# A change to a kernel

A Trainium2 kernel in raw Bass. Each change is traced through the code before it is run; then its result is given, and at the end why.

## The inputs

From the reference program:

~~~python
D_MODEL = 2048
BATCH = 1
SEQ = 256
DEPTH = 1
DEC_BATCH = 8
DEC_SEQ = 4
PAST_LEN = 1024
PAGE_SIZE = 128
MIX_W = D_MODEL
ATT_W = MIX_W // 2
POOL_W = MIX_W - ATT_W
ATT_HEAD_DIM = 128
ATT_HEADS = ATT_W // ATT_HEAD_DIM
POOL_WINDOWS = (2, 4, 8, 16)
POOL_GROUP_W = POOL_W // len(POOL_WINDOWS)
POOL_HIST = max(POOL_WINDOWS) - 1
IN_W = 3 * ATT_W + ATT_HEADS + POOL_W
Q_BLOCK = 128
PEER_HEADS = 8
PEER_NKEYS = 128
PEER_EXPERTS = PEER_NKEYS * PEER_NKEYS
PEER_TOPK = 16
PEER_QDIM = 256
PEER_HALF = PEER_QDIM // 2
PEER_BLOCK = 128
NORM_EPS = 1e-6
NEG_INF = -1e30
kernel_name = 'fox_pool_peer_hybrid_step'
~~~

The reference program's inputs, by name, type and shape:

~~~text
x_prompt: float32 [1, 256, 2048]
x_sample: float32 [8, 4, 2048]
c_prompt: float32 [1, 2048]
c_sample: float32 [8, 2048]
cache_k: float32 [1, 80, 128, 8, 128]
cache_v: float32 [1, 80, 128, 8, 128]
cache_logf: float32 [1, 80, 128, 8]
state_pool: float32 [1, 8, 15, 1024]
page_table: int32 [8, 8]
w_ada: float32 [1, 2048, 12288]
b_ada: float32 [1, 12288]
g_pre_mix: float32 [1, 2048]
g_post_mix: float32 [1, 2048]
g_pre_ffn: float32 [1, 2048]
g_post_ffn: float32 [1, 2048]
w_in: float32 [1, 2048, 4104]
b_f: float32 [1, 8]
w_pool: float32 [1, 4, 256, 256]
pool_scale: float32 [1, 1024]
w_out: float32 [1, 2048, 2048]
w_peer_q: float32 [1, 2048, 2048]
peer_subkeys: float32 [1, 8, 2, 128, 128]
peer_u: float32 [1, 16384, 2048]
peer_v: float32 [1, 16384, 2048]
~~~

## The kernel

This version passes the check below. Parts that the changes do not touch are left out, as marked.

~~~python
import numpy as np
import concourse.bass as bass
from concourse import mybir
F32 = mybir.dt.float32
U32 = mybir.dt.uint32
I32 = mybir.dt.int32
ALU = mybir.AluOpType
ACT = mybir.ActivationFunctionType
AX_X = mybir.AxisListType.X
P = 128
D = 2048
KC = D // P
NP_TOK, NB, NQ = 256, 8, 4
NS_TOK = NB * NQ
NT = NP_TOK + NS_TOK
ND = NT - P
NROW = 1 + NB
HEADS, HD = 8, 128
PAGES = 8
POOL_PAGES = 80
HIST = 15
WINDOWS = (2, 4, 8, 16)
SK = 128
TOPK = 16
SLOTS = 8
EPS = 1e-6
NEG = -1e30
LOWEST = -3.0e38
C_ID, C_ONE, C_NTRI, C_NONE, C_MASK, C_SUF = 0, 128, 256, 384, 512, 768
C_NT32, C_MNEW, C_IOTA, C_RC, C_PART, C_FOLD, C_END = 896, 928, 992, 1120, 1184, 1185, 1313
R_C, R_BADA, R_G, R_PS, R_BF, R_WF, R_END = 0, 144, 240, 304, 312, 320, 448
PHASES = [("ada01", 4, "AAAAAAAA"), ("p", 2, "WAWAWAWA"), ("q", 2, "WAWAWAWA"), ("kv0", 4, "WKKWKKAA"),
          ("kv1", 4, "WKKWKKAA"), ("v", 4, "VVVVVVVV"), ("out", 4, "OAOAOAOA"), ("ada5", 2, "AAAAAAAA"),
          ("peer", 68, "DDDDGGGG")]
DENSE = 4
Q_TILES, KEYS = KC, SK
class Phase:
    def __init__(self, rounds, kinds, used0, loads, gathers):
        self.rounds, self.kinds, self.used0 = rounds, kinds, used0
        self.gathers = [k in "KVG" for k in kinds]
        self.inc = [32 if k in "KV" else 16 for k in kinds]
        self.base = [(gathers if g else loads)[r] for r, g in enumerate(self.gathers)]
def ring_plan():
    plan, used, loads, gathers = {}, 1, [0] * SLOTS, [0] * SLOTS
    for name, rounds, kinds in PHASES:
        ph = plan[name] = Phase(rounds, kinds, used, loads, gathers)
        for r in range(SLOTS):
            (gathers if ph.gathers[r] else loads)[r] += rounds * ph.inc[r]
        used += rounds
    return plan
PLAN = ring_plan()
class Order:
    def __init__(self, eng, sem):
        self.eng, self.sem, self.base, self.k = eng, sem, 0, 0
    def __call__(self, ins):
        self.k += 1
        ins.then_inc(self.sem, 1)
        self.eng.wait_ge(self.sem, self.base + self.k)
    def enter(self, i, per, first=0):
        self.start, self.per = self.base + self.k - first * per, per
        self.base, self.k = self.start + i * per, 0
    def leave(self, count):
        assert self.k == self.per, (self.k, self.per)
        self.base, self.k = self.start + count * self.per, 0
def build(nc, x_t, cst_in, prm_in, w_ada, w_in, w_out, w_pq, cache_k, cache_v, cache_f, pages_bc, pages_col,
# ... lines 66 to 69 left out
    hT = sb("hT", [P, KC, NT], F32)
    big = sb("big", [P, 48 * NT + 6656 + 3 * HEADS * HD], F32)
# ... lines 72 to 75 left out
    cst = sb("cst", [P, C_END], F32)
# ... lines 77 to 86 left out
    PS = nc.alloc_psum_tensor("PS", [P, 8, 512], F32)
    psum_flat = PS[:, :, :].rearrange("p a b -> p (a b)")
    ident, ones = cst[:, C_ID:C_ID + P], cst[:, C_ONE:C_ONE + P]
# ... lines 90 to 103 left out
    NA = 8 * (HIST + NP_TOK)
    NX = NA + 8 * NB * (HIST + NQ)
    def ext(prompt, sample):
        return (prompt.rearrange("p (c t) -> p c t", c=8), sample.rearrange("p (c b t) -> p c b t", c=8, b=NB))
# ... lines 108 to 118 left out
    PT = [work[:, 5432 + 384 * n:5432 + 384 * (n + 1)] for n in range(2)]
# ... lines 120 to 122 left out
    PnT = work[0:32, 6264:6520].rearrange("p (g m) -> p g m", g=2)
    lfrows = work[0:NS_TOK, 6520:6648]
    PTs = hF[:, 0:2048].rearrange("p (g n m) -> p g n m", g=2, n=PAGES)
    Og = work[:, 0:2048].rearrange("p (g n) -> p g n", g=2)
    W = big[:, 0:KEYS * ND].rearrange("p (n t) -> p n t", t=ND)
    skT = big[:, 9728:11776].rearrange("p (k n) -> p k n", k=KC)
    q2T = big[:, 11776:16384].rearrange("p (k t) -> p k t", k=KC)
    scr = big[:, 16384:18432]
    small = big[:, 18432:20480]
    FREE_Q, FREE_SCR = 9728 // ND, 16384 // ND
    h2n = vF[:, 0:D]
    act, gate0, gate2s = (vF[:, 2048 + n * P:2176 + n * P] for n in range(3))
    lists = vF[:, 2432:2432 + 3 * ND].rearrange("p (c t) -> p c t", c=3)
    e1d, e2d, gate1, e1s, e2s = (cst[:, C_NTRI + n * P:C_NTRI + (n + 1) * P] for n in range(5))
    v16 = small[:, 0:256].rearrange("p (k n) -> p k n", n=TOPK)
    i16 = small[:, 256:512].bitcast(U32).rearrange("p (k n) -> p k n", n=TOPK)
    i16f = small[:, 512:768].rearrange("p (k n) -> p k n", n=TOPK)
    top = small[:, 768:896].rearrange("p (h n) -> p h n", n=TOPK)
    sel, sela, selb = (small[:, 896 + n * P:1024 + n * P].bitcast(U32).rearrange("p (h n) -> p h n", n=TOPK)
                       for n in range(3))
    saf, sbf, e1t, e2t = (small[:, 1280 + n * P:1408 + n * P] for n in range(4))
    eidx = small[:, 1792:1920]
    gsum = mxs[:, 0:8]
    grec = mxs[:, 8:16]
    fss = mxs[:, 16:19]
    iota = cst[:, C_IOTA:C_IOTA + P]
    hits2 = [hT[:, 4 * n:4 * n + 4, 0:P] for n in range(2)]
    hits1 = [hT[:, 8 + 2 * n:10 + 2 * n, 0:P].rearrange("p a (c i) -> p a c i", c=2) for n in range(2)]
    spreads = [hT[:, n, P:2 * P] for n in range(3)]
    fT = hT
    def sem(name):
        return nc.alloc_semaphore(name)
    landed = [sem(f"landed{n}") for n in range(SLOTS)]
    gathered = [sem(f"gathered{n}") for n in range(SLOTS)]
    used = [sem(f"used{n}") for n in range(SLOTS)]
    emptied = [sem(f"emptied{n}") for n in range(7)]
    (x_in, cst_ready, prm_ready, pages_in, hist_ready, wpool_ready, sk_ready, out_done) = map(sem, (
        "x_in", "cst_ready", "prm_ready", "pages_in", "hist_ready", "wpool_ready", "sk_ready", "out_done"))
    dve_own = sem("dve_own")
    sq_ready, ssq_done, var_ready, std_ready = map(sem, ("sq_ready", "ssq_done", "var_ready", "std_ready"))
    sqsum_ready, h2mul_ready = sem("sqsum_ready"), sem("h2mul_ready")
    biasT_done, bias_kept, k_kept = sem("biasT_done"), sem("bias_kept"), sem("k_kept")
    ada_summed, cstage_ready = sem("ada_summed"), sem("cstage_ready")
    silu_ready, adanat_kept, adaT_done, ada_kept = map(sem, ("silu_ready", "adanat_kept", "adaT_done", "ada_kept"))
    pgidx_ready, lfg_in, lfpT_done, lfp_kept, suf_done, suf_kept = map(sem, (
        "pgidx_ready", "lfg_in", "lfpT_done", "lfp_kept", "suf_done", "suf_kept"))
    h_ready, lf_done, lfabs_ready, lfexp_ready, lfu_ready, lfln_ready, lf_ready = map(sem, (
        "h_ready", "lf_done", "lfabs_ready", "lfexp_ready", "lfu_ready", "lfln_ready", "lf_ready"))
    kv_sent, pool_sent, pstage_ready = sem("kv_sent"), sem("pool_sent"), sem("pstage_ready")
    qz_ready, new_done, newmax_ready, negmax_ready, exp_ready = map(sem, (
        "qz_ready", "new_done", "newmax_ready", "negmax_ready", "exp_ready"))
    vnT_done, vn_kept, pooled_ready, pmap_done = map(sem, ("vnT_done", "vn_kept", "pooled_ready", "pmap_done"))
    sample_done = sem("sample_done")
    vn1_kept, a1_ready, hact_ready, zT_done, z_kept = map(sem, ("vn1_kept", "a1_ready", "hact_ready", "zT_done", "z_kept"))
    s_done, smax_ready, p_exp, p_ready, pT_done, pT_kept, att_done, att_kept = map(sem, (
        "s_done", "smax_ready", "p_exp", "p_ready", "pT_done", "pT_kept", "att_done", "att_kept"))
    psT_done, psT_kept, den_ready, og_kept, oT_done, oT_kept = map(sem, (
        "psT_done", "psT_kept", "den_ready", "og_kept", "oT_done", "oT_kept"))
    x1_ready, h2_ready, h2T_done, h2n_kept = map(sem, ("x1_ready", "h2_ready", "h2T_done", "h2n_kept"))
    sc_done, sc_read, gsub_ready, gexp_ready = map(sem, ("sc_done", "sc_read", "gsub_ready", "gexp_ready"))
    uidx_ready, act_ready, gelu_ready, f_ready, fT_done, fT_kept, y_ready = map(sem, (
        "uidx_ready", "act_ready", "gelu_ready", "f_ready", "fT_done", "fT_kept", "y_ready"))
    gates_ready, lists_done, lists_kept, hits_ready, gw_done, w_ready = map(sem, (
        "gates_ready", "lists_done", "lists_kept", "hits_ready", "gw_done", "w_ready"))
    sums_ready, folded, fvar_ready, froot_ready, spread_ready, fcopy_ready, quarter_ready = map(sem, (
        "sums_ready", "folded", "fvar_ready", "froot_ready", "spread_ready", "fcopy_ready", "quarter_ready"))
    UNITS = 2 * HEADS
    OUT_FILLS = (15, 15, 6, 4)
    PEER = PLAN["peer"]
    GROUPS = ND // 4
    SCORES_AT, LISTS_AT, EXP_AT, HITS_AT = (12, 40), 82, (60, 80), (88, 4)
    def dense_slot(n):
        return n % DENSE, n // DENSE
    def gather_slot(n):
        return DENSE + n % (SLOTS - DENSE), n // (SLOTS - DENSE)
    U0, V0 = Q_TILES, Q_TILES + KEYS
    FILLS_U = (23, 23, 14)
    TILE_ROWS = (P, P, NS_TOK)
    TILE_COLS = [(0, P), (P, 2 * P), (2 * P, NT)]
    def arrived(eng, ph, r, i):
        eng.wait_ge((gathered if ph.gathers[r] else landed)[r], i * ph.inc[r] + (ph.base[r] + ph.inc[r]))
    block = nc.Block()
    blk = block.__enter__()
    @blk.sync
    def _(sp):
        for r in range(SLOTS):
            sp.sem_inc(used[r], 1)
        sp.dma_start(prm[:, :], prm_in).then_inc(prm_ready, 16)
        sp.dma_start(cst[:, :], cst_in).then_inc(cst_ready, 16)
        def stream(phase, tile_of, start=0, end=None):
            ph = PLAN[phase]
            with sp.Fori(start, end or ph.rounds) as i:
                for r in range(SLOTS):
                    if not ph.gathers[r]:
                        kind = ph.kinds[r]
                        sp.wait_ge(used[r], i + ph.used0)
                        sp.dma_start(ring[:, r, :], tile_of(kind, ph.kinds[:r].count(kind), i)).then_inc(landed[r], 16)
# ... lines 220 to 234 left out
        for b in range(2):
            sp.wait_ge(emptied[b], 1 + OUT_FILLS[b])
        sp.wait_ge(used[1], PLAN["v"].used0 + 4)
        sp.dma_start(kv_out, uT[:, 8:24, :]).then_inc(kv_sent, 16)
# ... lines 239 to 242 left out
        def stream_dense(table, first, count):
            with sp.Fori(0, count // DENSE) as i:
                for r in range(DENSE):
                    sp.wait_ge(used[r], i + (PEER.used0 + first // DENSE))
                    sp.dma_start(ring[:, r, :], table[i * DENSE + r]).then_inc(landed[r], 16)
# ... lines 248 to 286 left out
        def gather_rows(table, first, n0, n1):
            for n in range(n0, n1):
                r, i = gather_slot(first + n)
                pool.wait_ge(used[r], PEER.used0 + i)
                pool.indirect_dma_start(
                    out=ring[:, r, :], out_offset=None, in_=table,
                    in_offset=bass.IndirectOffsetOnAxis(ap=uidx[:, n:n + 1], axis=0)).then_inc(gathered[r], 16)
# ... lines 294 to 298 left out
    def _(a):
        fn = nc.scalar.activation
# ... lines 301 to 304 left out
        a.wait_ge(x_in, 16)
        fn(hT[:, :, :], xT[:, :, :], ACT.Square).then_inc(sq_ready, 1)
        def root(n, c0=0, c1=NT):
            a.wait_ge(var_ready, n + 1)
            fn(rstd[:, c0:c1], rstd[:, c0:c1], ACT.Sqrt).then_inc(std_ready, 1)
        def keep_adanat(count, bank=7):
            a.wait_ge(ada_summed, count)
            fn(ada_nat[:, :], PS[:, bank, :], ACT.Copy).then_inc(adanat_kept, 1)
        keep_adanat(1)
        root(0)
# ... lines 315 to 319 left out
        a.wait_ge(zT_done, 1)
        fn(rstd[0:HEADS, :], PS[0:HEADS, 6, 0:NT], ACT.Copy).then_inc(z_kept, 1)
        a.wait_ge(lfabs_ready, 1)
        fn(lfs[:, 1], lfs[:, 1], ACT.Exp).then_inc(lfexp_ready, 1)
        a.wait_ge(lfu_ready, 1)
        fn(lfs[:, 3], lfs[:, 2], ACT.Ln).then_inc(lfln_ready, 1)
        def evacuate(phase, kind, chunk0, banks, one):
            ph = PLAN[phase]
            slots = [r for r in range(SLOTS) if ph.kinds[r] == kind]
            with a.Fori(0, ph.rounds) as i:
                for n, r in enumerate(slots):
                    a.wait_ge(used[r], i + (ph.used0 + 1))
                    bank = n % banks
                    one(i * len(slots) + (chunk0 + n), bank).then_inc(emptied[bank], 1)
        def keep_u(n, bank):
            return fn(uT[:, bass.ds(n, 1), :], PS[:, bank:bank + 1, 0:NT], ACT.Copy)
        def sampled_exp(g):
            a.wait_ge(negmax_ready, g + 1)
            fn(Pnat[:, g, :], Pnat[:, g, :], ACT.Exp, bias=mxs[:, 64 + g:65 + g],
               accum_out=mxs[:, 66 + g:67 + g]).then_inc(exp_ready, 1)
            fn(Snew[:, g, :], Snew[:, g, :], ACT.Exp, bias=mxs[:, 64 + g:65 + g],
               accum_out=mxs[:, 68 + g:69 + g]).then_inc(exp_ready, 1)
        def keep_psT(g):
            a.wait_ge(psT_done, g + 1)
            fn(PTs[:, g].rearrange("p (a b) m -> p a (b m)", a=2), PS[:, 2:4, :], ACT.Copy)
            fn(PnT[:, g, :], PS[0:32, 6, P * g:P * (g + 1)], ACT.Copy).then_inc(psT_kept, 1)
        evacuate("p", "W", 24, 4, keep_u)
        evacuate("q", "W", 0, 4, keep_u)
        keep_adanat(3)
        evacuate("kv0", "W", 8, 2, keep_u)
        for n in range(8):
            a.wait_ge(pmap_done, n + 1)
            fn(mixT[:, 8 + n, :], PS[:, n % 3, 0:NT], ACT.Copy,
               scale=prm[:, R_PS + n:R_PS + n + 1]).then_inc(emptied[n % 3], 1)
        sampled_exp(0)
        a.wait_ge(pool_sent, 16)
# ... lines 356 to 359 left out
        a.wait_ge(vnT_done, 2)
        fn(vnat[:, 1, :].rearrange("p (a b) -> p a b", a=2), PS[:, 4:6, :], ACT.Copy).then_inc(vn1_kept, 1)
        def keep_og(g):
            a.wait_ge(used[7], PLAN["v"].used0 + 2 * (g + 1))
            fn(Og[:, g, :].rearrange("p (a b) -> p a b", a=2), PS[:, 6:8, :], ACT.Copy,
               scale=mxs[:, 72 + g:73 + g]).then_inc(og_kept, 1)
        def keep_pT(h):
            a.wait_ge(pT_done, 2 * h + 2)
            if h >= 2:
                a.wait_ge(att_done, h - 1)
            fn(PT[h % 2], PS[:, 2 + h % 2, 0:384], ACT.Copy).then_inc(pT_kept, 1)
        def keep_att(h):
            a.wait_ge(att_done, h + 1)
            fn(mixT[:, h, 0:NP_TOK], PS[:, 4 + h % 2, 0:NP_TOK], ACT.Copy).then_inc(att_kept, 1)
        for u in range(UNITS + 5):
            if u < UNITS:
# ... lines 376 to 392 left out
        def keep_m(n, bank):
            keep_u(n, bank)
            return fn(uT[:, bass.ds(n + KC, 1), :], PS[:, bank:bank + 1, 0:NT], ACT.Square)
# ... lines 396 to 398 left out
        for g in range(4):
            a.wait_ge(x1_ready, g + 1)
            fn(hT[:, 4 * g:4 * g + 4, :], xT[:, 4 * g:4 * g + 4, :], ACT.Square).then_inc(sq_ready, 1)
        root(2)
        for g in range(4):
# ... lines 404 to 407 left out
        def keep_q(n, bank):
            return fn(q2T[:, n, :], PS[:, bank, 0:NT], ACT.Copy)
        for n in range(Q_TILES):
            r, i = dense_slot(n)
            bank = 5 + n % 2 if n < 4 else (n - 4) % 3
            a.wait_ge(used[r], PEER.used0 + i + 1)
            keep_q(n, bank).then_inc(emptied[bank], 1)
            if n == 1:
                a.wait_ge(h2T_done, 1)
                fn(h2n.rearrange("p (a b) -> p a b", a=4), PS[:, 0:4, :], ACT.Copy).then_inc(h2n_kept, 1)
            if n == 3:
                keep_adanat(6)
        def exp_gates(t):
            a.wait_ge(gsub_ready, t + 1)
            g = (gate0, gate1, gate2s)[t][0:TILE_ROWS[t], :]
            fn(g, g, ACT.Exp).then_inc(gexp_ready, 1)
        for n in range(KEYS):
            r, i = dense_slot(U0 + n)
            if n == EXP_AT[0]:
                exp_gates(0)
                exp_gates(1)
            if n == EXP_AT[1]:
                exp_gates(2)
            if n == FREE_Q:
                a.wait_ge(sc_done, 6)
            if n == FREE_SCR:
                a.wait_ge(lists_kept, 1)
            a.wait_ge(used[r], PEER.used0 + i + 1)
            fn(W[:, n, :], PS[:, n % 3, 0:ND], ACT.Gelu).then_inc(emptied[n % 3], 1)
        a.wait_ge(act_ready, 1)
        fn(act, act, ACT.Gelu).then_inc(gelu_ready, 1)
        r, i = dense_slot(V0 + KEYS - 1)
        a.wait_ge(used[r], PEER.used0 + i + 1)
        fn(ring[:, 0, :], psum_flat[:, 0:D], ACT.Square, accum_out=fss[:, 1:2]).then_inc(sums_ready, 1)
        fn(ring[:, 1, 0:512], PS[:, 4, :], ACT.Square, accum_out=fss[:, 2:3]).then_inc(sums_ready, 1)
        a.wait_ge(f_ready, 1)
        fn(ring[:, 2, :], h2n, ACT.Square, accum_out=fss[:, 0:1]).then_inc(sums_ready, 1)
        a.wait_ge(fvar_ready, 1)
        fn(fss, fss, ACT.Sqrt).then_inc(froot_ready, 1)
        a.wait_ge(sample_done, 1)
        fn(fT[:, :, NP_TOK:NT].rearrange("p (j c) m -> p j c m", c=4),
           PS[:, 6, :].rearrange("p (c j m) -> p j c m", c=4, j=4), ACT.Copy).then_inc(fT_kept, 1)
    @blk.tensor
    def _(pe):
        mm = nc.tensor.matmul
        fills = [0] * 7
        def ada_edge(opening, bank=7):
            for j in range(4):
                last = mm(PS[32 * j:32 * j + NROW, bank, :], mask2[:, 0:NROW], cst[:, 0:512],
                          start=opening, stop=not opening, skip_group_check=True)
            if not opening:
                last.then_inc(ada_summed, 1)
        def ada_tile(ph, r, i, c_rows, bank=7):
            arrived(pe, ph, r, i)
            for j in range(4):
                last = mm(PS[32 * j:32 * j + NROW, bank, :], c_rows, ring[:, r, 512 * j:512 * (j + 1)],
                          start=False, stop=False, skip_group_check=True)
            last.then_inc(used[r], 1)
        def turn_ada(count, bank=7):
            pe.wait_ge(adanat_kept, count)
            for c in range(4):
                last = nc.tensor.transpose(PS[:, bank, P * c:P * c + P], ada_nat[:, P * c:P * c + P], ident)
            last.then_inc(adaT_done, 1)
        def log_forget_turn():
            pe.wait_ge(lfg_in, 16)
            for h in range(HEADS):
                last = nc.tensor.transpose(PS[:, 5, 64 * h:64 * h + 64], lfg[:, P * h:P * h + P], ident[0:64, 0:64])
            last.then_inc(lfpT_done, 1)
        def log_forget_sums():
            pe.wait_ge(lfp_kept, 1)
            mm(PS[:, 5, :], suffix, lfp, start=True, stop=False)
            mm(PS[:, 5, :], ones, lfsuf, start=False, stop=True).then_inc(suf_done, 1)
        def log_forget_rows():
            pe.wait_ge(suf_kept, 1)
            for g in range(2):
                for n in range(PAGES):
                    last = nc.tensor.transpose(PS[:, (0, 2)[g] + n // 4, P * (n % 4):P * (n % 4) + P],
                                               bias[:, g, n, :], ident)
            last.then_inc(biasT_done, 1)
# ... lines 487 to 514 left out
        def chunk(ph, r, i, bank, fill, src, groups_ready=None):
            pe.wait_ge(emptied[bank], fill)
            arrived(pe, ph, r, i)
            for k in range(KC):
                if groups_ready is not None and k % 4 == 0:
                    pe.wait_ge(groups_ready, k // 4 + 1)
                last = mm(PS[:, bank, 0:NT], ring[:, r, P * k:P * (k + 1)], src[:, k, :],
                          start=(k == 0), stop=(k == KC - 1))
            last.then_inc(used[r], 1)
        def four_and_four(phase, src, staged):
            ph = PLAN[phase]
            with pe.Fori(0, ph.rounds) as i:
                for r in range(SLOTS):
                    if r % 2 == 0:
                        chunk(ph, r, i, r // 2, i + (fills[r // 2] + 1), src)
                    else:
                        if r == 1:
                            pe.wait_ge(cstage_ready, i + (staged + 1))
                        ada_tile(ph, r, i, cstage[:, r // 2, :])
            for b in range(4):
                fills[b] += ph.rounds
        def k_slots(ph, g, i, pair, r):
            for m in (r, r + 1):
                arrived(pe, ph, m, i)
            for h in range(HEADS):
                for b in range(4):
                    at = P * h + 1024 * (b % 2)
                    last = mm(PS[32 * b:32 * b + 32, 4 + pair, 0:P], qz[:, h, 4 * g + b, :],
                              ring[:, r + b // 2, at:at + P],
                              start=(h == 0), stop=(h == HEADS - 1), skip_group_check=True)
                    if h == HEADS - 1 and b % 2:
                        last.then_inc(used[r + b // 2], 1)
# ... lines 547 to 556 left out
        for g in range(2):
# ... lines 558 to 569 left out
            if g == 0:
                for b in range(2):
                    pe.wait_ge(emptied[b], fills[b] + 1)
                for gg in range(2):
                    for h in range(HEADS):
# ... lines 575 to 582 left out
                for n in range(8):
                    w, dc, bank = n // 2, n % 2, n % 3
                    pe.wait_ge(emptied[bank], fills[bank] + 1)
                    fills[bank] += 1
                    for c in range(2):
# ... lines 588 to 592 left out
        def turn_sampled_p(g):
            for n in range(PAGES):
                nc.tensor.transpose(PS[:, 2 + n // 4, P * (n % 4):P * (n % 4) + P], Pnat[:, g, P * n:P * n + P], ident)
            nc.tensor.transpose(PS[0:32, 6, P * g:P * (g + 1)], Snew[:, g, :], ident).then_inc(psT_done, 1)
        pe.wait_ge(newmax_ready, 1)
        pe.wait_ge(exp_ready, 2)
        pe.wait_ge(emptied[2], fills[2] + 1)
        turn_sampled_p(0)
        for b in range(2):
            pe.wait_ge(emptied[b], fills[b] + 1)
        pe.wait_ge(k_kept, 9)
        for t, rows in enumerate(TILE_ROWS):
# ... lines 605 to 611 left out
        def scores(u):
            h, qt = u // 2, u % 2
            mm(PS[:, qt, 0:P * (qt + 1)], uT[:, h, P * qt:P * qt + P], uT[:, 8 + h, 0:P * (qt + 1)],
               start=True, stop=False, skip_group_check=True)
            mm(PS[:, qt, 0:P * (qt + 1)], lfs[:, 5, 0, h:h + 1].broadcast_to([P, P]),
               cst[:, C_NTRI:C_NTRI + P * (qt + 1)], start=False, stop=False, skip_group_check=True)
            if qt:
                mm(PS[:, qt, P:2 * P], lfs[:, 5, 1, h:h + 1].broadcast_to([P, P]), negtri,
                   start=False, stop=False, skip_group_check=True)
            mm(PS[:, qt, P * qt:P * (qt + 1)], ident, mask2[:, P:2 * P],
               start=False, stop=True, skip_group_check=True).then_inc(s_done, 1)
        def turn_p(u):
            h, qt = u // 2, u % 2
            pe.wait_ge(p_ready, u + 1)
            if qt == 0 and h >= 2:
                pe.wait_ge(pT_kept, h - 1)
            if qt == 0:
                last = nc.tensor.transpose(PS[:, 2 + h % 2, 0:P], S_sb[u % 4][:, 0:P], ident)
            else:
                nc.tensor.transpose(PS[:, 2 + h % 2, P:2 * P], S_sb[u % 4][:, 0:P], ident)
                last = nc.tensor.transpose(PS[:, 2 + h % 2, 2 * P:3 * P], S_sb[u % 4][:, P:2 * P], ident)
            last.then_inc(pT_done, 1)
        def attend(h):
            pe.wait_ge(pT_kept, h + 1)
            if h >= 2:
                pe.wait_ge(att_kept, h - 1)
            bank = 4 + h % 2
            mm(PS[:, bank, 0:2 * P], vnat[:, 0, P * h:P * h + P], PT[h % 2][:, 0:2 * P],
               start=True, stop=False, skip_group_check=True)
            mm(PS[:, bank, P:2 * P], vnat[:, 1, P * h:P * h + P], PT[h % 2][:, 2 * P:3 * P],
               start=False, stop=True, skip_group_check=True).then_inc(att_done, 1)
# ... lines 643 to 691 left out
        pe.wait_ge(sqsum_ready, 1)
        mm(PS[:, 6, 0:NT], ones, sqsum, start=True, stop=True).then_inc(ssq_done, 1)
        turn_ada(5)
        ph = PLAN["ada5"]
# ... lines 696 to 706 left out
        def key_scores(t, h0=0, h1=HEADS):
            rows = TILE_ROWS[t]
            for k in range(2 * h0, 2 * h1):
                last = mm(PS[0:rows, 4 + k // 4, P * (k % 4):P * (k % 4) + P], q2T[:, k, P * t:P * t + rows],
                          skT[:, k, :], start=True, stop=True)
            last.then_inc(sc_done, 1)
        def keys_filled(banks):
            for b in banks:
                pe.wait_ge(emptied[b], fills[b] + 1)
        pe.wait_ge(sk_ready, 16)
        for n in range(Q_TILES):
# ... lines 718 to 743 left out
        def turn_lists():
            pe.wait_ge(gates_ready, 1)
            for c, (tile1, sample) in enumerate(((e1d, e1s), (e2d, e2s), (gate1, gate2s))):
                nc.tensor.transpose(PS[:, 3, ND * c:ND * c + P], tile1, ident)
                last = nc.tensor.transpose(PS[:, 3, ND * c + P:ND * (c + 1)], sample[0:NS_TOK, :],
                                           ident[0:NS_TOK, 0:NS_TOK])
            last.then_inc(lists_done, 1)
        def spread_gates(g):
            pe.wait_ge(hits_ready, g + 1)
            if g >= 2:
                pe.wait_ge(w_ready, g - 1)
            for q in range(4):
                last = mm(PS[:, 5 + g % 2, 64 * q:64 * q + 64], hits2[g % 2][:, q, :], hits1[g % 2][:, q // 2, q % 2, :],
                          start=True, stop=True)
            last.then_inc(gw_done, 1)
        assert tuple(fills[0:3]) == FILLS_U
        for n in range(KEYS):
            r, i = dense_slot(U0 + n)
            bank = n % 3
            if n == SCORES_AT[0]:
                pe.wait_ge(sc_read, 4)
                key_scores(1)
            if n == SCORES_AT[1]:
                pe.wait_ge(sc_read, 5)
                key_scores(2)
            if n == LISTS_AT:
                turn_lists()
            if 0 <= n - HITS_AT[0] < GROUPS:
                spread_gates(n - HITS_AT[0])
            pe.wait_ge(emptied[bank], fills[bank] + 1)
            fills[bank] += 1
            arrived(pe, PEER, r, i)
            for k in range(KC):
                last = mm(PS[:, bank, 0:ND], ring[:, r, P * k:P * (k + 1)], hT[:, k, P:NT],
                          start=(k == 0), stop=(k == KC - 1))
            last.then_inc(used[r], 1)
        keys_filled(range(3))
        pe.wait_ge(lists_kept, 1)
        pe.wait_ge(w_ready, GROUPS)
        for n in range(KEYS):
            r, i = dense_slot(V0 + n)
            if 0 <= n - HITS_AT[1] < GROUPS:
                spread_gates(GROUPS + n - HITS_AT[1])
            if n == KEYS // 2:
                pe.wait_ge(w_ready, 2 * GROUPS)
            arrived(pe, PEER, r, i)
            for j in range(4):
                mm(PS[:, j, :], W[:, n, 0:P], ring[:, r, 512 * j:512 * (j + 1)],
                   start=(n == 0), stop=(n == KEYS - 1), skip_group_check=True)
            for j in range(4):
                last = mm(PS[32 * j:32 * j + 32, 4, :], W[:, n, P:ND], ring[:, r, 512 * j:512 * (j + 1)],
                          start=(n == 0), stop=(n == KEYS - 1), skip_group_check=True)
            last.then_inc(used[r], 1)
        pe.wait_ge(sums_ready, 2)
# ... lines 798 to 814 left out
    def _(dve):
        own = Order(dve, dve_own)
        v = nc.vector
        def norm(n, c0=0, c1=NT, bank=6, meanwhile=None):
            dve.wait_ge(ssq_done, n + 1)
            v.tensor_scalar(rstd[:, c0:c1], PS[:, bank, 0:c1 - c0], 1.0 / D, EPS, ALU.mult,
                            ALU.add).then_inc(var_ready, 1)
            if meanwhile:
                meanwhile()
            dve.wait_ge(std_ready, n + 1)
            own(v.reciprocal(rstd[:, c0:c1], rstd[:, c0:c1]))
        def rows9(a, n=NQ):
            return a[:, :, 1:NROW].unsqueeze(3).broadcast_to([P, KC, NB, n])
        def by_batch(a):
            return a.rearrange("p k (b i) -> p k b i", i=NQ)
        def over_tokens(c0=0, c1=NT):
            return rstd[:, c0:c1].unsqueeze(1).broadcast_to([P, KC, c1 - c0])
        def keep_ada(count, n, bank=7):
            dve.wait_ge(adaT_done, count)
            return v.tensor_tensor(
                adaT[:, bass.ds(n * KC, KC), :].rearrange("p (j c) n -> p c j n", c=4),
                PS[:, bank, :].rearrange("p (c j n) -> p c j n", c=4, j=4)[:, :, :, 0:NROW],
                b_ada[:, bass.ds(n * KC, KC)].rearrange("p (j c) -> p c j", c=4).unsqueeze(3)
                .broadcast_to([P, 4, 4, NROW]), ALU.add).then_inc(ada_kept, 1)
        def gain(n):
            return gains[:, n, :].unsqueeze(2).broadcast_to([P, KC, NROW])
        def stage_c(phase, k0, n):
            ph = PLAN[phase]
            with dve.Fori(0, ph.rounds) as i:
                dve.wait_ge(used[7], i + ph.used0)
                v.tensor_copy(cstage[:, 0:n, :], cT[:, bass.ds(i * n + k0, n), :]).then_inc(cstage_ready, 1)
# ... lines 846 to 890 left out
        own(v.tensor_tensor(lfs[0:32, 0, 2, :], PS[0:32, 5, 16:24], bf[0:32], ALU.add))
        v.scalar_tensor_tensor(lfs[:, 1], lfs[:, 0], -1.0, lfs[:, 0], ALU.mult, ALU.min).then_inc(lfabs_ready, 1)
        dve.wait_ge(lfexp_ready, 1)
        own(v.tensor_scalar(lfs[:, 2], lfs[:, 1], 1.0, None, ALU.add))
        own(v.tensor_scalar(lfs[:, 4], lfs[:, 2], -1.0, None, ALU.add))
        own(v.tensor_tensor(lfs[:, 4], lfs[:, 1], lfs[:, 4], ALU.subtract))
        v.tensor_scalar(lfs[:, 5], lfs[:, 0], 0.0, None, ALU.min).then_inc(lfu_ready, 1)
        own(v.reciprocal(lfs[:, 1], lfs[:, 2]))
        own(v.tensor_tensor(lfs[:, 4], lfs[:, 4], lfs[:, 1], ALU.mult))
# ... lines 900 to 907 left out
        for b in range(4):
            dve.wait_ge(emptied[b], 1 + 2)
        dve.wait_ge(hist_ready, 16)
        (pa, sa) = extA
# ... lines 912 to 938 left out
        for b in range(4):
            dve.wait_ge(emptied[b], 1 + 4)
        own(v.tensor_scalar(uT[:, 0:8, :], uT[:, 0:8, :], float(HD) ** -0.5, None, ALU.mult))
        for h in range(HEADS):
# ... lines 943 to 946 left out
        for g in range(2):
            ph = PLAN[f"kv{g}"]
            with dve.Fori(0, ph.rounds) as i:
# ... lines 950 to 952 left out
                at = work[:, bass.ds(i * 256 + (3384 + 1024 * g), 256)].rearrange("p (a b) -> p a b", a=2)
                v.tensor_tensor(at, PS[:, 4:6, 0:P], at, ALU.add).then_inc(k_kept, 1)
            if g == 0:
                dve.wait_ge(new_done, 1)
# ... lines 957 to 971 left out
        def before_exp(u):
            dve.wait_ge(s_done, u + 1)
            own(v.tensor_reduce(mxs[:, 32 + u:33 + u], PS[:, u % 2, 0:P * (1 + u % 2)], AX_X, ALU.max))
            v.tensor_scalar(mxs[:, u:u + 1], mxs[:, 32 + u:33 + u], -1.0, None, ALU.mult).then_inc(smax_ready, 1)
        def after_exp(u):
            buf = S_sb[u % 4][:, 0:P * (1 + u % 2)]
            dve.wait_ge(p_exp, u + 1)
            own(v.reciprocal(mxs[:, 48 + u:49 + u], mxs[:, 16 + u:17 + u]))
            v.tensor_scalar(buf, buf, mxs[:, 48 + u:49 + u], None, ALU.mult).then_inc(p_ready, 1)
# ... lines 981 to 1002 left out
        with dve.Fori(0, ph.rounds) as i:
# ... lines 1004 to 1006 left out
            for n in range(4):
                dve.wait_ge(emptied[n], i + (OUT_FILLS[n] + 2))
                own(v.tensor_tensor(sqsum, sqsum, uF[:, bass.ds(i * (4 * NT) + (KC + n) * NT, NT)], ALU.add))
            own.leave(ph.rounds)
# ... lines 1011 to 1029 left out
        for k in range(KC):
            last = v.scalar_tensor_tensor(hT[:, k, 0:NP_TOK], xT[:, k, 0:NP_TOK], A2[:, k, 0:1],
                                          rstd[:, 0:NP_TOK], ALU.mult, ALU.mult)
            if k % 4 == 3:
                last.then_inc(h2mul_ready, 1)
        def choose(t, h0=0, h1=HEADS):
            hs, nh, ks = slice(h0, h1), h1 - h0, range(2 * h0, 2 * h1)
            n = TILE_ROWS[t]
# ... lines 1038 to 1108 left out
        def gates(t):
            n = TILE_ROWS[t]
            g3 = (gate0, gate1, gate2s)[t].rearrange("p (h n) -> p h n", n=TOPK)[0:n]
            dve.wait_ge(gexp_ready, t + 1)
            own(v.tensor_reduce(gsum[0:n], g3, AX_X, ALU.add))
            own(v.reciprocal(grec[0:n], gsum[0:n]))
            own(v.tensor_tensor(g3, g3, grec[0:n].unsqueeze(2).broadcast_to([n, HEADS, TOPK]), ALU.mult))
        def expert_products(n0, n1):
            for n in range(n0, n1):
                r, i = gather_slot(n)
                arrived(dve, PEER, r, i)
                v.scalar_tensor_tensor(ring[:, r, :], ring[:, r, :], 1.0, h2n, ALU.mult, ALU.mult,
                                       accum_out=act[:, n:n + 1]).then_inc(used[r], 1)
        def expert_sums(n0, n1):
            for n in range(n0, n1):
                r, i = gather_slot(P + n)
                arrived(dve, PEER, r, i)
                if n:
                    before, j = gather_slot(P + n - 1)
                    dve.wait_ge(used[before], PEER.used0 + j + 1)
                v.scalar_tensor_tensor(h2n, ring[:, r, :], act[:, n:n + 1], h2n, ALU.mult,
                                       ALU.add).then_inc(used[r], 1)
        def find_hits(g):
            half, t0, b = g // GROUPS, 4 * (g % GROUPS), g % 2
            if g >= 2:
                dve.wait_ge(gw_done, g - 1)
            v.tensor_tensor(hits2[b], iota.unsqueeze(1).broadcast_to([P, 4, P]),
                            lists[:, 1, t0:t0 + 4].unsqueeze(2).broadcast_to([P, 4, P]), ALU.is_equal)
            quad = hits1[b]
            own(v.tensor_tensor(quad, iota[:, 64 * half:64 * half + 64].unsqueeze(1).unsqueeze(1)
                                .broadcast_to([P, 2, 2, 64]),
                                lists[:, 0, t0:t0 + 4].rearrange("p (a c) -> p a c", a=2).unsqueeze(3)
                                .broadcast_to([P, 2, 2, 64]), ALU.is_equal))
            v.tensor_tensor(quad, quad, lists[:, 2, t0:t0 + 4].rearrange("p (a c) -> p a c", a=2).unsqueeze(3)
                            .broadcast_to([P, 2, 2, 64]), ALU.mult).then_inc(hits_ready, 1)
        def weigh(g):
            half, t0 = g // GROUPS, 4 * (g % GROUPS)
            dve.wait_ge(gw_done, g + 1)
            at = W[:, 64 * half:64 * half + 64, t0:t0 + 4]
            v.tensor_tensor(at, at, PS[:, 5 + g % 2, 0:256].rearrange("p (q i) -> p i q", q=4),
                            ALU.mult).then_inc(w_ready, 1)
        def kept_keys(count):
            for b in range(3):
                dve.wait_ge(emptied[b], 1 + FILLS_U[b] + (count - b + 2) // 3)
        def spread(step, n0, n1, parts):
            n, at = len(parts) + 1, n0
            for m in range(n):
                to = n0 + (n1 - n0) * (m + 1) // n
                if to > at:
                    step(at, to)
                at = to
                if m < n - 1:
                    next(parts[m])
        for _ in choose(0, 0, 1):
            pass
        dve.wait_ge(h2n_kept, 1)
        expert_products(0, 4)
        for _ in choose(0, 1, 2):
            pass
        keep_ada(6, 5)
        dve.wait_ge(ada_kept, 7)
        own(v.tensor_tensor(G2, G2, gain(3), ALU.mult))
        expert_products(4, 14)
        middle = choose(0, 2, 5)
        spread(expert_products, 14, 28, [middle] * 6)
        for _ in middle:
            pass
        spread(expert_products, 28, 52, [choose(0, 5, 8)] * 7)
        spread(expert_products, 52, 76, [choose(1)] * 7)
        spread(expert_products, 76, 98, [choose(2)] * 7)
        gates(0)
        gates(1)
        expert_products(98, 102)
        gates(2)
        dve.sem_inc(gates_ready, 1)
        expert_products(102, 104)
        dve.wait_ge(lists_done, 1)
        own(v.tensor_copy(lists, PS[:, 3, 0:3 * ND].rearrange("p (c t) -> p c t", c=3)))
        dve.sem_inc(lists_kept, 1)
        r, i = dense_slot(Q_TILES - 1)
        dve.wait_ge(used[r], PEER.used0 + i + 1)
        kept_keys(KEYS // 2)
        for g in range(GROUPS):
            find_hits(g)
            if 104 + g < P:
                expert_products(104 + g, 105 + g)
            if 104 + g == P - 1:
                dve.wait_ge(used[gather_slot(P - 1)[0]], PEER.used0 + gather_slot(P - 1)[1] + 1)
                dve.sem_inc(act_ready, 1)
            if g:
                weigh(g - 1)
        weigh(GROUPS - 1)
        own(v.memset(h2n, 0.0))
        dve.wait_ge(gelu_ready, 1)
        own(v.tensor_tensor(act, gate0, act, ALU.mult))
        kept_keys(KEYS)
        for g in range(GROUPS, 2 * GROUPS):
            find_hits(g)
            expert_sums(g - GROUPS, g - GROUPS + 1)
            if g > GROUPS:
                weigh(g - 1)
        weigh(2 * GROUPS - 1)
        expert_sums(GROUPS, P)
        r, i = gather_slot(2 * P - 1)
        dve.wait_ge(used[r], PEER.used0 + i + 1)
        dve.sem_inc(f_ready, 1)
        r, i = dense_slot(V0 + KEYS - 1)
        dve.wait_ge(used[r], PEER.used0 + i + 1)
        dve.wait_ge(sums_ready, 1)
        v.tensor_copy(ring[:, 3, :], psum_flat[:, 0:D]).then_inc(fcopy_ready, 1)
        dve.wait_ge(sums_ready, 2)
        v.tensor_copy(ada_nat[:, :], PS[:, 4, :]).then_inc(fcopy_ready, 1)
# ... lines 1221 to 1229 left out
        def add_tile(c0, k0, k1):
            for k in range(k0, k1):
                last = v.scalar_tensor_tensor(xT[:, k, c0:c0 + P], PS[:, k // 4, P * (k % 4):P * (k % 4) + P],
                                              G2[:, k, 0:1], xT[:, k, c0:c0 + P], ALU.mult, ALU.add)
            return last
# ... lines 1235 to 1269 left out
def kernel(x_prompt, x_sample, c_prompt, c_sample, cache_k, cache_v, cache_logf, state_pool, page_table,
# ... lines 1271 to 1274 left out
    def arr(a):
        return np.ascontiguousarray(np.asarray(a))
    def cols(a):
        return arr(a).reshape(-1, P, a.shape[1]).transpose(1, 0, 2)
    def tiles(w):
        w = arr(w)
        return arr(w.reshape(KC, P, -1, P).transpose(2, 1, 0, 3).reshape(-1, P, D))
# ... lines 1282 to 1317 left out
    args = {n: nc.dram_tensor(n, a.shape, mybir.dt.from_np(a.dtype), kind="ExternalInput").ap()
            for n, a in arrays.items()}
    args.update({n: nc.dram_tensor(n, s, F32, kind="ExternalOutput").ap() for n, s in outs.items()})
# ... lines 1321 to 1335 left out
~~~

## The check

Each version is built for the chip and then run in the instruction-level simulator with its race detector on. The run must end, and the outputs must be finite and agree with the reference within bounds. A version can fail by a data race, a semaphore race, a deadlock, NaN or inf, wrong values, a read of memory that it has not written, or a refusal by the build. The simulator fills memory that was never written with NaN and refuses most reads of bytes that still belong to an earlier tile. The race detector takes semaphore waits and drains, with what follows from them, as order. Queue order serves between TensorE's matmuls and transposes, except in the row-tile case below; on another engine it does not order a compute instruction's write after an earlier compute instruction's read, whatever the distance. It also counts as data races, when nothing orders them, two engines on one PSUM bank and 32-partition quadrant, reads included; two matmuls from different row tiles of one tiling mode into one bank and quadrant; and two Pool instructions in which different Q7 cores both read or both write the same 16 partitions, the cores being counted from each operand's start partition. A wait on an engine's compute instruction covers its earlier compute instructions. Most reads of SBUF or PSUM bytes last written under another tensor's name are refused, padding included.

## Change 1, to the kernel above

~~~diff
--- before.py
+++ after.py
@@ -129,11 +129,12 @@
     q2T = big[:, 11776:16384].rearrange("p (k t) -> p k t", k=KC)
     scr = big[:, 16384:18432]
     small = big[:, 18432:20480]
-    FREE_Q, FREE_SCR = 9728 // ND, 16384 // ND
+    FREE_Q = 9728 // ND
     h2n = vF[:, 0:D]
     act, gate0, gate2s = (vF[:, 2048 + n * P:2176 + n * P] for n in range(3))
     lists = vF[:, 2432:2432 + 3 * ND].rearrange("p (c t) -> p c t", c=3)
     e1d, e2d, gate1, e1s, e2s = (cst[:, C_NTRI + n * P:C_NTRI + (n + 1) * P] for n in range(5))
+    fresh = cst[:, C_NTRI:C_NTRI + 4 * ND].rearrange("p (n t) -> p n t", n=4)
     v16 = small[:, 0:256].rearrange("p (k n) -> p k n", n=TOPK)
     i16 = small[:, 256:512].bitcast(U32).rearrange("p (k n) -> p k n", n=TOPK)
     i16f = small[:, 512:768].rearrange("p (k n) -> p k n", n=TOPK)
@@ -147,7 +148,7 @@
     fss = mxs[:, 16:19]
     iota = cst[:, C_IOTA:C_IOTA + P]
     hits2 = [hT[:, 4 * n:4 * n + 4, 0:P] for n in range(2)]
-    hits1 = [hT[:, 8 + 2 * n:10 + 2 * n, 0:P].rearrange("p a (c i) -> p a c i", c=2) for n in range(2)]
+    hits1 = [hT[:, 8 + 4 * n:12 + 4 * n, 0:P] for n in range(2)]
     spreads = [hT[:, n, P:2 * P] for n in range(3)]
     fT = hT
     def sem(name):
@@ -184,13 +185,15 @@
         "uidx_ready", "act_ready", "gelu_ready", "f_ready", "fT_done", "fT_kept", "y_ready"))
     gates_ready, lists_done, lists_kept, hits_ready, gw_done, w_ready = map(sem, (
         "gates_ready", "lists_done", "lists_kept", "hits_ready", "gw_done", "w_ready"))
+    ones_set, fresh_used = map(sem, ("ones_set", "fresh_used"))
     sums_ready, folded, fvar_ready, froot_ready, spread_ready, fcopy_ready, quarter_ready = map(sem, (
         "sums_ready", "folded", "fvar_ready", "froot_ready", "spread_ready", "fcopy_ready", "quarter_ready"))
     UNITS = 2 * HEADS
     OUT_FILLS = (15, 15, 6, 4)
     PEER = PLAN["peer"]
     GROUPS = ND // 4
-    SCORES_AT, LISTS_AT, EXP_AT, HITS_AT = (12, 40), 82, (60, 80), (88, 4)
+    SCORES_AT, LISTS_AT, EXP_AT, HITS_AT = (12, 38), 78, (56, 75), 84
+    LATE, GELU_AT, SUMS_AT = 84, HITS_AT + 34, 35
     def dense_slot(n):
         return n % DENSE, n // DENSE
     def gather_slot(n):
@@ -430,12 +433,20 @@
                 exp_gates(2)
             if n == FREE_Q:
                 a.wait_ge(sc_done, 6)
-            if n == FREE_SCR:
+            if n == LATE:
                 a.wait_ge(lists_kept, 1)
+                fn(W[:, LATE:KEYS, :], ones[:, 0:1].unsqueeze(2).broadcast_to([P, KEYS - LATE, ND]),
+                   ACT.Copy).then_inc(ones_set, 1)
+            if n == GELU_AT:
+                a.wait_ge(act_ready, 1)
+                fn(act, act, ACT.Gelu).then_inc(gelu_ready, 1)
             a.wait_ge(used[r], PEER.used0 + i + 1)
-            fn(W[:, n, :], PS[:, n % 3, 0:ND], ACT.Gelu).then_inc(emptied[n % 3], 1)
-        a.wait_ge(act_ready, 1)
-        fn(act, act, ACT.Gelu).then_inc(gelu_ready, 1)
+            if n < LATE:
+                fn(W[:, n, :], PS[:, n % 3, 0:ND], ACT.Gelu).then_inc(emptied[n % 3], 1)
+            else:
+                if n >= LATE + 4:
+                    a.wait_ge(fresh_used, n - LATE - 3)
+                fn(fresh[:, n % 4, :], PS[:, n % 3, 0:ND], ACT.Gelu).then_inc(emptied[n % 3], 1)
         r, i = dense_slot(V0 + KEYS - 1)
         a.wait_ge(used[r], PEER.used0 + i + 1)
         fn(ring[:, 0, :], psum_flat[:, 0:D], ACT.Square, accum_out=fss[:, 1:2]).then_inc(sums_ready, 1)
@@ -753,7 +764,7 @@
             if g >= 2:
                 pe.wait_ge(w_ready, g - 1)
             for q in range(4):
-                last = mm(PS[:, 5 + g % 2, 64 * q:64 * q + 64], hits2[g % 2][:, q, :], hits1[g % 2][:, q // 2, q % 2, :],
+                last = mm(PS[:, 5 + g % 2, P * q:P * (q + 1)], hits2[g % 2][:, q, :], hits1[g % 2][:, q, :],
                           start=True, stop=True)
             last.then_inc(gw_done, 1)
         assert tuple(fills[0:3]) == FILLS_U
@@ -768,8 +779,8 @@
                 key_scores(2)
             if n == LISTS_AT:
                 turn_lists()
-            if 0 <= n - HITS_AT[0] < GROUPS:
-                spread_gates(n - HITS_AT[0])
+            if 0 <= n - HITS_AT < GROUPS:
+                spread_gates(n - HITS_AT)
             pe.wait_ge(emptied[bank], fills[bank] + 1)
             fills[bank] += 1
             arrived(pe, PEER, r, i)
@@ -782,10 +793,8 @@
         pe.wait_ge(w_ready, GROUPS)
         for n in range(KEYS):
             r, i = dense_slot(V0 + n)
-            if 0 <= n - HITS_AT[1] < GROUPS:
-                spread_gates(GROUPS + n - HITS_AT[1])
-            if n == KEYS // 2:
-                pe.wait_ge(w_ready, 2 * GROUPS)
+            if n == LATE:
+                pe.wait_ge(fresh_used, KEYS - LATE)
             arrived(pe, PEER, r, i)
             for j in range(4):
                 mm(PS[:, j, :], W[:, n, 0:P], ring[:, r, 512 * j:512 * (j + 1)],
@@ -1129,24 +1138,27 @@
                 v.scalar_tensor_tensor(h2n, ring[:, r, :], act[:, n:n + 1], h2n, ALU.mult,
                                        ALU.add).then_inc(used[r], 1)
         def find_hits(g):
-            half, t0, b = g // GROUPS, 4 * (g % GROUPS), g % 2
+            t0, b = 4 * g, g % 2
             if g >= 2:
                 dve.wait_ge(gw_done, g - 1)
             v.tensor_tensor(hits2[b], iota.unsqueeze(1).broadcast_to([P, 4, P]),
                             lists[:, 1, t0:t0 + 4].unsqueeze(2).broadcast_to([P, 4, P]), ALU.is_equal)
-            quad = hits1[b]
-            own(v.tensor_tensor(quad, iota[:, 64 * half:64 * half + 64].unsqueeze(1).unsqueeze(1)
-                                .broadcast_to([P, 2, 2, 64]),
-                                lists[:, 0, t0:t0 + 4].rearrange("p (a c) -> p a c", a=2).unsqueeze(3)
-                                .broadcast_to([P, 2, 2, 64]), ALU.is_equal))
-            v.tensor_tensor(quad, quad, lists[:, 2, t0:t0 + 4].rearrange("p (a c) -> p a c", a=2).unsqueeze(3)
-                            .broadcast_to([P, 2, 2, 64]), ALU.mult).then_inc(hits_ready, 1)
+            for q in range(4):
+                last = v.tensor_scalar(hits1[b][:, q, :], iota, lists[:, 0, t0 + q:t0 + q + 1],
+                                       lists[:, 2, t0 + q:t0 + q + 1], ALU.is_equal, ALU.mult)
+            last.then_inc(hits_ready, 1)
         def weigh(g):
-            half, t0 = g // GROUPS, 4 * (g % GROUPS)
+            t0 = 4 * g
             dve.wait_ge(gw_done, g + 1)
-            at = W[:, 64 * half:64 * half + 64, t0:t0 + 4]
-            v.tensor_tensor(at, at, PS[:, 5 + g % 2, 0:256].rearrange("p (q i) -> p i q", q=4),
+            if g:
+                dve.wait_ge(fresh_used, min(g, GROUPS - 2))
+            at = W[:, :, t0:t0 + 4]
+            v.tensor_tensor(at, at, PS[:, 5 + g % 2, :].rearrange("p (q i) -> p i q", q=4),
                             ALU.mult).then_inc(w_ready, 1)
+        def blend(n):
+            dve.wait_ge(emptied[n % 3], FILLS_U[n % 3] + n // 3 + 2)
+            dve.wait_ge(w_ready, min(GROUPS, n - LATE + 1))
+            v.tensor_tensor(W[:, n, :], W[:, n, :], fresh[:, n % 4, :], ALU.mult).then_inc(fresh_used, 1)
         def kept_keys(count):
             for b in range(3):
                 dve.wait_ge(emptied[b], 1 + FILLS_U[b] + (count - b + 2) // 3)
@@ -1173,42 +1185,45 @@
         spread(expert_products, 14, 28, [middle] * 6)
         for _ in middle:
             pass
-        spread(expert_products, 28, 52, [choose(0, 5, 8)] * 7)
-        spread(expert_products, 52, 76, [choose(1)] * 7)
-        spread(expert_products, 76, 98, [choose(2)] * 7)
+        spread(expert_products, 28, 50, [choose(0, 5, 8)] * 7)
+        spread(expert_products, 50, 72, [choose(1)] * 7)
+        spread(expert_products, 72, 93, [choose(2)] * 7)
         gates(0)
         gates(1)
-        expert_products(98, 102)
+        expert_products(93, 97)
         gates(2)
         dve.sem_inc(gates_ready, 1)
-        expert_products(102, 104)
+        expert_products(97, 99)
         dve.wait_ge(lists_done, 1)
         own(v.tensor_copy(lists, PS[:, 3, 0:3 * ND].rearrange("p (c t) -> p c t", c=3)))
         dve.sem_inc(lists_kept, 1)
         r, i = dense_slot(Q_TILES - 1)
         dve.wait_ge(used[r], PEER.used0 + i + 1)
-        kept_keys(KEYS // 2)
+        kept_keys(LATE)
         for g in range(GROUPS):
             find_hits(g)
-            if 104 + g < P:
-                expert_products(104 + g, 105 + g)
-            if 104 + g == P - 1:
+            if g >= 2:
+                blend(LATE + g - 2)
+            if 99 + g < P:
+                expert_products(99 + g, 100 + g)
+            if 99 + g == P - 1:
                 dve.wait_ge(used[gather_slot(P - 1)[0]], PEER.used0 + gather_slot(P - 1)[1] + 1)
                 dve.sem_inc(act_ready, 1)
+                own(v.memset(h2n, 0.0))
+            if g == SUMS_AT:
+                dve.wait_ge(gelu_ready, 1)
+                own(v.tensor_tensor(act, gate0, act, ALU.mult))
+            if g >= SUMS_AT:
+                expert_sums(g - SUMS_AT, g - SUMS_AT + 1)
+            if g == 1:
+                dve.wait_ge(ones_set, 1)
             if g:
                 weigh(g - 1)
         weigh(GROUPS - 1)
-        own(v.memset(h2n, 0.0))
-        dve.wait_ge(gelu_ready, 1)
-        own(v.tensor_tensor(act, gate0, act, ALU.mult))
-        kept_keys(KEYS)
-        for g in range(GROUPS, 2 * GROUPS):
-            find_hits(g)
-            expert_sums(g - GROUPS, g - GROUPS + 1)
-            if g > GROUPS:
-                weigh(g - 1)
-        weigh(2 * GROUPS - 1)
-        expert_sums(GROUPS, P)
+        for n in range(LATE + GROUPS - 2, KEYS):
+            blend(n)
+            expert_sums(GROUPS - SUMS_AT + n - (LATE + GROUPS - 2), GROUPS - SUMS_AT + n - (LATE + GROUPS - 2) + 1)
+        expert_sums(GROUPS - SUMS_AT + KEYS - (LATE + GROUPS - 2), P)
         r, i = gather_slot(2 * P - 1)
         dve.wait_ge(used[r], PEER.used0 + i + 1)
         dve.sem_inc(f_ready, 1)
~~~

### Trace

**Step 1. The hunks in order.** Here ND = 160, GROUPS = 40, KEYS = 128.
- Views: `FREE_SCR` goes; `fresh` = cst columns 256..895 as 4 × 160.
- `hits1` becomes hT chunks 8..11 and 12..15, columns 0..127.
- New semaphores `ones_set` and `fresh_used`.
- Constants: scores at 12 and 38, lists at 78, exps at 56 and 75, hits at 84; LATE = 84, GELU_AT = 118, SUMS_AT = 35.
- ScalarE: at n = 84 it fills W rows 84..127 with ones; tiles 84..127 go to `fresh[n % 4]`; the act Gelu moves to n = 118.
- TensorE: each gate group fills all 512 columns of bank 5 or 6; there is one pass of 40 groups at n = 84..123; the V loop waits `fresh_used` 44 at n = 84.
- VectorE: `find_hits` uses `tensor_scalar`, `weigh` covers all keys, `blend` is new, and the product and sum loops are reindexed.

**Step 2. Who else owns the bytes of `fresh`?** `e1d, e2d, gate1, e1s, e2s` cover the same 640 columns. `turn_lists` reads them on TensorE, VectorE waits `lists_done`, copies `lists` under `own`, then increments `lists_kept`. ScalarE waits `lists_kept` 1 at n = 84, before the first `fresh` write. `ident`, `ones` (0..255) and `iota` (992..) lie outside. Closed by `a.wait_ge(lists_kept, 1)`.

**Step 3. Ones into W[84:128].** These are big columns 13440..20479: the rest of q2T, then scr and small. Key-score reads of q2T are covered by `sc_done` 6 at n = 60. Uses of scr and small by `choose` precede `lists_kept`; the body of `choose` is left out, but the old version put the same wait before writing these two regions. The source `ones[:, 0:1].unsqueeze(2).broadcast_to([P, 44, 160])` has unit dims and an SBUF source, and is legal. VectorE waits `ones_set` before `weigh(0)`.

**Step 4. Hits and gate banks.** hT chunks 12..15, columns 0..127, were last read by the Q tiles; VectorE waits `used` for tile 15 before `find_hits(0)`. U tiles read hT columns 128..287 only. The two pointer scalars are both F32. Four disjoint writes precede an increment on the last, which covers the earlier ones. Reuse for g ≥ 2 waits `gw_done` g-1. Four single start/stop matmuls share a bank at disjoint columns; each only overwrites, so clearing the bits hurts nothing. Reuse of banks 5 and 6 waits `w_ready` g-1, meaning weigh(g-2) is done.

**Step 5. Can the earlier thresholds block?** ScalarE at 56 needs `gsub_ready` 2, from `choose(1)`, fed by scores issued at TensorE n = 12. At 75 it needs `choose(2)`, fed at n = 38. TensorE at 78 needs `gates_ready`, hence ScalarE's exps at 75, hence tiles through 74, already computed. `kept_keys(84)` asks for 28 tiles on each bank: 86//3, 85//3, 84//3. No cycle here.

**Step 6. The fresh ring.** ScalarE at n = 88 waits `fresh_used` 1, blend(84), the last reader of slot 0. At n = 127 it waits 40, which is blend(123), also slot 3. `blend(n)` waits `emptied[n%3]` at FILLS_U + n//3 + 2; for n = 84 that is 23 + 30 = 53 = 1 + 23 + 29 tiles on bank 0. The count is exact.

**Step 7. Middle trips for deadlock.** At g = 35 VectorE does find_hits(35), then blend(117), needing tile 117. TensorE reaches it after spread_gates(33), needing hits 34 and `w_ready` 32, both met. ScalarE's tile 117 needs `fresh_used` 30; 33 are issued. The act Gelu at 118 needs `act_ready`, raised at g = 28. `gelu_ready` then releases VectorE. Closed without a cycle.

**Step 8. Expert sums.** Products run 99+g up to 127 at g = 28; `h2n` is cleared after `used` of the last product. Sums are 0..4 at g = 35..39, 5..10 in the tail loop, then 11..127. Each index occurs once, and each sum waits for its predecessor.

**Step 9. Does weigh follow blend safely?** In iteration g the blends issued number g-1, and weigh(g-1) waits `fresh_used` min(g-1, 38). At g = 2 that is 1 of 1; at g = 39 it is 38 of 38. weigh(39) waits min(39, 38) = 38, with 38 issued. All earlier blends are covered. The products commute, so interleaving leaves values right.

**Step 10. Does blend follow weigh safely?** The line is `dve.wait_ge(w_ready, min(GROUPS, n - LATE + 1))`.
- g = 2: blend(84) waits 1; weigh(0) alone is issued. Good.
- g = 20: blend(102) waits 19; weigh(0)..weigh(18) are issued. Good.
- g = 39: blend(121) waits 38; weigh(0)..weigh(37) are issued. Good.

After it, iteration 39 issues weigh(38), and then `weigh(GROUPS - 1)` follows outside the loop. The tail starts with blend(122), which waits min(40, 39) = 39, while 40 weighs are issued. Weigh(38) meets that value, so weigh(39) may still be in flight.

**Step 11. Do the bytes overlap, and does anything else order them?** weigh(39) writes `W[:, :, 156:160]`, row 122 included; blend(122) reads and writes `W[:, 122, :]`, all 160 columns. Its other wait is `emptied[2]` for tile 122. ScalarE's tile 122 needs `fresh_used` 35 and TensorE's tile 122, which follows spread_gates(38) and so `w_ready` 37. None of these implies weigh(39). No `own` stands between the two instructions. Page "VectorE: DVE Perf Modes" of the Trainium skill states that the flush between Vector operations does not make a same-engine read-after-write safe; the tail of a just-written tile was read stale. This pair is adjacent, with a write both read and overwritten.

**Step 12. Remaining places.** blend(123) waits 40, which comes too late for row 122. The V loop waits `w_ready` 40, and from n = 84 `fresh_used` 44, before reading the late rows; banks 0..2 are guarded by `keys_filled`, bank 3 by `lists_kept`.

**Step 13. Weighing.** Addresses, counts of tiles, operands and the wait graph hold. One fault is left, fixed by program text on every schedule: weigh(39) against blend(122) on W row 122, columns 156..159, with a threshold one too low. The detector should report a data race on VectorE in the tail loop.

Verdict before the run: it fails with a data race (chance of passing: 7 in 100).

### Result

The version failed with a data race.

~~~text
RaceCondition: Single-core race (core 0)
READ(big) without proper synchronization with prior op WRITE(big) which is DVE instruction #1138, but this READ is only synchronized with DVE instructions through #1137.
Prior Instruction I-10463 : DVE TensorTensor wait:S[fresh_used]>=38 out=[dt.float32@big_set+156:[[23552, 128], [160, 128], [1, 4]]] in=[dt.float32@big_set+156:[[23552, 128], [160, 128], [1, 4]], dt.float32@PS_set+3072:[[4096, 128], [1, 128], [128, 4]]] op=AluOpType.mult  update:S[w_ready]++1
Current Instruction I-10466 : DVE TensorTensor wait:S[w_ready]>=39 out=[dt.float32@big_set+19520:[[23552, 128], [1, 160]]] in=[dt.float32@big_set+19520:[[23552, 128], [1, 160]], dt.float32@cst_set+576:[[1313, 128], [1, 160]]] op=AluOpType.mult  update:S[fresh_used]++1
~~~

## Trying a fix

Steps 10 and 11 found it: I-10463, at `big_set+156`, is `weigh(39)`; I-10466, at 19520 = 122 × 160, is `blend(122)`, whose `w_ready` 39 stops at `weigh(38)`. A repair must wait 40 for tail blends only; in-loop `blend(121)` has just 38 weighs behind it.

~~~diff
--- before.py
+++ after.py
@@ -1221,4 +1221,5 @@
                 weigh(g - 1)
         weigh(GROUPS - 1)
+        dve.wait_ge(w_ready, GROUPS)
         for n in range(LATE + GROUPS - 2, KEYS):
             blend(n)
~~~

The added wait for `w_ready` 40 follows the fortieth weigh, so `blend(122)` starts only after `weigh(39)` has written columns 156..159. It cannot block: `weigh(39)` needs `gw_done` 40 and `fresh_used` 38, both produced without the tail. In-loop thresholds stay as they were. The remaining risk is a second fault that this race stopped the run from reaching, in the tail sums, the late V rows or left-out lines; the printed counts there agree. Chance of passing: 88 in 100.

The patched version passed the check.

The pass confirms that waiting for `w_ready` 40 ahead of the tail supplies the missing order, and that no further fault shows in the simulator; the patched version was not run on a chip. The patch cures the fault. It awaits `weigh(39)`, which the tail needs anyway, so no part of the change is lost; the tail's own `w_ready` waits become redundant. The threshold inside `blend` is another place to mend.

## Why change 1 failed

The deciding rule, from the check's terms and the Vector engine page of the Trainium skill, is that queue order does not make a same-engine read-after-write safe. Before the change there was no `blend`, and the weighs touched disjoint parts of W. The page measured stale data when the next instruction read a freshly written tail at once. Here the shared columns come last in a 160-element row, so harm on a chip is not settled (not run).

The trace in hindsight. Steps 10 and 11 decided it, and they hold: the threshold, the count of weighs issued and the shared columns recount as given there.

Step 3 leaned on `choose`, whose body is left out. The pass of the patched version supports, in the simulator, what steps 2 to 9 closed: the reuse of cst columns, the ones fill, the `fresh` ring, the full gate banks and the wait graph. The trace named no second fault, and the run showed none.

To carry over. When a consumer waits for a running count of a producer on its own engine, recount the threshold where the loop ends: a producer issued after the last iteration can leave the first tail consumer's wait one too low, and where the two share bytes Vector queue order does not fill that gap.
